# A change to a kernel

A Trainium2 kernel in Tile for eight cores. Each change is traced through the code before it is run; then its result is given, and at the end why.

## The inputs

From the reference program:

~~~python
D_MODEL = 1024
BATCH = 1
SEQ = 256
DEPTH = 2
POOL_WINDOWS = (2, 4, 8, 16)
POOL_GROUPS = len(POOL_WINDOWS)
POOL_GROUP_DIM = D_MODEL // POOL_GROUPS
POOL_WIDTH = POOL_GROUPS * POOL_GROUP_DIM
ATTN_GROUPS = ((128, 1), (512, 4), (2048, 16))
HEADS_PER_GROUP = 4
N_HEADS = HEADS_PER_GROUP * len(ATTN_GROUPS)
HEAD_DIM = D_MODEL // 8
ATTN_WIDTH = N_HEADS * HEAD_DIM
ATTN_OUT = HEADS_PER_GROUP * HEAD_DIM
Q_BLOCK = 64
NEG_INF = -1e30
N_BUCKETS = 32
MAX_DISTANCE = 1024
D_FF = ((8 * D_MODEL // 3 + 255) // 256) * 256
CONV_WIDTH = 3
EPS = 1e-6
SPLITS = [int(s) for s in np.cumsum([POOL_WIDTH, ATTN_WIDTH, ATTN_WIDTH, ATTN_WIDTH, D_MODEL])]
IN_WIDTH = POOL_WIDTH + 3 * ATTN_WIDTH + 2 * D_MODEL
kernel_name = "hybrid_pool_dilated_attn_convffn_encoder"
_drawn_inputs = setup_float32
def setup_float32(seed: int = 0) -> dict:
    key = jax.random.key(0)
    ks = jax.random.split(key, 16)
    f32 = jnp.float32
    def nrm(k, shape, scale):
        return jax.random.normal(k, shape, f32) * scale
    return {
        "x": nrm(ks[0], (BATCH, SEQ, D_MODEL), 1.0),
        "w_in": nrm(ks[1], (DEPTH, D_MODEL, IN_WIDTH), D_MODEL ** -0.5),
        "w_pool": nrm(ks[2], (DEPTH, POOL_GROUPS, POOL_GROUP_DIM, POOL_GROUP_DIM), POOL_GROUP_DIM ** -0.5),
        "pool_scale": 1.0 + nrm(ks[3], (DEPTH, POOL_WIDTH), 0.02),
        "w_a": nrm(ks[4], (DEPTH, POOL_WIDTH, D_MODEL), POOL_WIDTH ** -0.5),
        "w_b": nrm(ks[5], (DEPTH, ATTN_OUT, D_MODEL), ATTN_OUT ** -0.5),
        "w_o": nrm(ks[6], (DEPTH, D_MODEL, D_MODEL), D_MODEL ** -0.5),
        "norm1": 1.0 + nrm(ks[7], (DEPTH, D_MODEL), 0.02),
        "norm2": 1.0 + nrm(ks[8], (DEPTH, D_MODEL), 0.02),
        "w_up": nrm(ks[9], (DEPTH, D_MODEL, 2 * D_FF), D_MODEL ** -0.5),
        "conv_w": nrm(ks[10], (DEPTH, CONV_WIDTH, D_FF), CONV_WIDTH ** -0.5),
        "conv_b": nrm(ks[11], (DEPTH, D_FF), 0.01),
        "w_down": nrm(ks[12], (DEPTH, D_FF, D_MODEL), D_FF ** -0.5),
        "rel_bias": nrm(ks[13], (N_BUCKETS, N_HEADS), 0.2),
        "norm_f": 1.0 + nrm(ks[14], (D_MODEL,), 0.02),
    }
def setup_float32(seed=0):
    import zlib
    import numpy as np
    out = dict(_drawn_inputs(seed))
    spreads = {}
    factors = {'pool_scale': 4.464,
     'norm1': 3.899,
     'norm2': 2.82,
     'conv_b': 8.0,
     'rel_bias': 3.55,
     'norm_f': 2.887}
    for name, (base, spread) in spreads.items():
        noise = np.random.default_rng([zlib.crc32(name.encode()), seed]).standard_normal(out[name].shape)
        drawn = base * np.exp(spread * noise) if base else spread * noise
        out[name] = __import__('jax').numpy.asarray(drawn.astype(out[name].dtype))
    for name, factor in factors.items():
        out[name] = (out[name] * factor).astype(out[name].dtype)
    return out
def setup_inputs():
    return {k: jnp.asarray(v).astype(jnp.bfloat16) for k, v in setup_float32(0).items()}
~~~

## The kernel

This version passes the check below. Lines that stand in the diff are not repeated here, as marked.

~~~python
import numpy as np
import ml_dtypes
import concourse.bass as bass
from concourse import mybir
A = mybir.ActivationFunctionType
OP = mybir.AluOpType
AX = mybir.AxisListType
BF = mybir.dt.bfloat16
F32 = mybir.dt.float32
GROUPS = [list(range(8))]
P = 128
S = 256
D = 1024
DFF = 2816
FC = DFF // 8
FT = [(0, 128), (128, 128), (256, 96)]
NEG = -1.0e30
EPS = 1e-6
ALL8 = ("core_a", "core_b", "hbm")
WINDOWS = (2, 4, 8, 16)
def input_shard_spec():
    return {
        "w_pool": (None, ("core_a", "core_b"), None, "hbm"),
        "pool_scale": (None, ALL8),
        "w_a": (None, None, ALL8),
        "w_b": (None, None, ALL8),
        "w_o": (None, ALL8, None),
        "w_down": (None, ALL8, None),
        "conv_w": (None, None, ALL8),
        "conv_b": (None, ALL8),
    }
def _buckets(rel):
    n = -rel
    half = 16
    ret = (n < 0).astype(np.int32) * half
    n = np.abs(n)
    max_exact = 8
    large = max_exact + (np.log(np.maximum(n, 1) / max_exact)
                         / np.log(1024 / max_exact) * (half - max_exact)).astype(np.int32)
    large = np.minimum(large, half - 1)
    return (ret + np.where(n < max_exact, n, large)).astype(np.int32)
def _onehot():
    out = np.zeros((2, 33, 4, 256), np.float32)
    x = np.arange(255) - 127
    for p in range(2):
        ds = [2 * x - p, 2 * x + 1 - p, 2 * x, 2 * x]
        ok = [np.abs(ds[0]) <= 64, np.abs(ds[1]) <= 64, ds[2] % 4 == 0, ds[3] % 16 == 0]
        for b in range(4):
            bk = np.where(ok[b], _buckets(ds[b]), 32)
            out[p, bk, b, np.arange(255)] = 1.0
            out[p, 32, b, 255] = 1.0
    return out.astype(ml_dtypes.bfloat16)
def _pool_mats():
    perm = np.concatenate([np.arange(0, S, 2), np.arange(1, S, 2)])
    out = np.zeros((4, S, S), np.float32)
    i = np.arange(S)
    for g, w in enumerate(WINDOWS):
        lo = np.clip(i - w // 2, 0, S)
        hi = np.clip(i - w // 2 + w, 0, S)
        t = np.zeros((S, S), np.float32)
        for r in range(S):
            t[lo[r]:hi[r], r] = 1.0 / (hi[r] - lo[r])
            t[r, r] -= 1.0
        out[g] = t[perm][:, perm]
    return out.astype(ml_dtypes.bfloat16)
def kernel(tc, ins, outs):
    nc = tc.nc
    out = outs[0]
    ident_np = np.eye(P, dtype=np.float32).astype(ml_dtypes.bfloat16)
    c_id = nc.inline_tensor(ident_np, name="c_id")
    c_anti = nc.inline_tensor(np.ascontiguousarray(ident_np[::-1]), name="c_anti")
    c_hot = nc.inline_tensor(_onehot(), name="c_hot")
    c_pool = nc.inline_tensor(_pool_mats(), name="c_pool")
# ... lines 74 to 79 stand in the diff
        tc.sbuf_pool(name="wt", bufs=1) as wp,
        tc.sbuf_pool(name="sb", bufs=1) as sb,
        tc.sbuf_pool(name="tmp", bufs=2) as tmp,
        tc.sbuf_pool(name="xb", bufs=2) as xb,
        tc.psum_pool(name="ps", bufs=8) as pp,
        tc.tile_pool(name="dr", bufs=1, space=bass.MemoryType.DRAM) as drp,
# ... lines 86 to 170 stand in the diff
            for b in range(2):
                blk = b2 * 2 + b
                g = max(0, blk - 1)
# ... lines 174 to 195 stand in the diff
                nc.tensor.matmul(pt[:, j * P:(j + 1) * P], xf[:, j, k * P:(k + 1) * P], diag[:, j, :], start=True, stop=True)
# ... lines 197 to 278 stand in the diff
            ssum = tmp.tile([P, 1], F32, name="ssum")
            nc.scalar.activation(pr[:], lg[:], A.Exp, bias=nmx[:], accum_out=ssum[:])
            rsum = tmp.tile([P, 1], F32, name="rsum")
            nc.vector.reciprocal(rsum[:], ssum[:])
            dg = tmp.tile([P, P], BF, name="dg")
# ... lines 284 to 300 stand in the diff
            pT = tmp.tile([P, 4, P], BF, name="pT")
            nc.vector.tensor_copy(pT[:], pt[:].rearrange("p (b t) -> p b t", b=4))
            zp = ps()
            for j in range(2):
                for ct in range(2):
                    nc.tensor.matmul(zp[:, j * P:(j + 1) * P], us[:, ct, j * P:(j + 1) * P], WPO[l][:, ct, :], start=(ct == 0), stop=(ct == 1))
            zs = tmp.tile([P, 2, P], BF, name="zs")
            nc.scalar.copy(zs[:], zp[:, 0:256].rearrange("p (c t) -> p c t", c=2))
            po = ps()
            for b in range(4):
                nc.tensor.matmul(po[:, 0:P], vv[:, b, :], pT[:, b, :], start=(b == 0), stop=(b == 3))
            at = tmp.tile([P, P], BF, name="at")
            nc.vector.tensor_copy(at[:], po[:, 0:P])
            po2 = ps()
# ... lines 315 to 391 stand in the diff
            eng.dma_start(out=ov[two].rearrange("a i d -> i a d"), in_=fin[:, 4 * two:4 * two + 4, :])
~~~

## The check

Each version is built for the chip and then run in the instruction-level simulator with its race detector on. The run must end, and the outputs must be finite and agree with the reference within bounds. A version can fail by a data race, a semaphore race, a deadlock, NaN or inf, wrong values, a read of memory that it has not written, or a refusal by the build. The simulator fills memory that was never written with NaN and refuses most reads of bytes that still belong to an earlier tile. Tile gives a tile its slot at its first write; tiles of one tag take their slots in the order in which the code first writes them, while other ready work may be reordered; a deadlock over slots is found when the kernel is built.

## Change 1, to the kernel above

~~~diff
--- before.py
+++ after.py
@@ -74,6 +74,7 @@
     spid = nc.sync.partition_id()
     sh = nc.sync.snap(spid // 2)
     sp = nc.sync.snap(spid % 2)
+    vp = nc.vector.snap(nc.vector.partition_id() % 2)
     tpid = nc.tensor.partition_id()
     tp1 = nc.tensor.snap(tpid % 2)
     with (
@@ -86,85 +87,83 @@
     ):
         def ps(dt=F32, n=512):
             return pp.tile([P, n], dt, name="ps", tag="ps")
+        gates = {}
+        def gate_on(ins, key):
+            if key and key in gates:
+                tc.add_manual_dep(ins.ins, gates[key], mybir.DependencyInfo(mybir.DependencyClass.Sync, mybir.DependencyReason.DATA), reason="load window")
+            return ins
         ident = wp.tile([P, P], BF, name="ident")
+        anti = wp.tile([P, P], BF, name="anti")
+        rb = wp.tile([33, 3], BF, name="rb")
+        hot = wp.tile([33, 4, 256], BF, name="hot")
+        xf = sb.tile([P, 2, D], BF, name="xf")
+        sm = sb.tile([42, P], BF, name="sm")
+        cwt = sb.tile([8, FC], BF, name="cwt")
+        xo = sb.tile([32, D], BF, name="xo")
+        nc.vector.memset(rb[:], NEG)
+        for j in range(2):
+            nc.sync.dma_start(out=xf[64 * j:64 * j + 64], in_=ins["x"][0].rearrange("(q i two) d -> q i two d", two=2, q=2)[j])
         nc.sync.dma_start(out=ident[:], in_=c_id[:, :])
-        xf = sb.tile([P, 2, D], BF, name="xf")
-        nc.sync.dma_start(out=xf[:], in_=ins["x"][0].rearrange("(i two) d -> i two d", two=2))
-        rb = wp.tile([33, 3], BF, name="rb")
-        nc.vector.memset(rb[:], NEG)
-        for g in range(3):
-            nc.scalar.dma_start(out=rb[0:32, g:g + 1], in_=ins["rel_bias"][:, bass.ds((nc.scalar.partition_id() // 2) + 4 * g, 1)])
-        hot = wp.tile([33, 4, 256], BF, name="hot")
-        nc.sync.dma_start(out=hot[:], in_=c_hot[:, :, :, :].rearrange("a k b x -> k a b x")[:, bass.ds(sp, 1), :, :].rearrange("k a b x -> k (a b) x"))
-        anti = wp.tile([P, P], BF, name="anti")
-        nc.sync.dma_start(out=anti[:], in_=c_anti[:, :])
-        vec = wp.tile([P, 5, 8], BF, name="vec")
-        for l in range(2):
-            nc.scalar.dma_start(out=vec[:, l, :], in_=ins["norm1"][l].rearrange("(k p) -> p k", p=P))
-        for l in range(2):
-            nc.scalar.dma_start(out=vec[:, 2 + l, :], in_=ins["norm2"][l].rearrange("(k p) -> p k", p=P))
-        nc.scalar.dma_start(out=vec[:, 4, :], in_=ins["norm_f"][:].rearrange("(k p) -> p k", p=P))
-        gv = wp.tile([P, 5, 8], F32, name="gv")
-        nc.vector.tensor_copy(gv[:], vec[:])
         WI = [wp.tile([P, 8, 13 * P], BF, name="wi0", tag="wi"), None]
         CQ0, CQ1, CQ2, CK1, CK2, CK0, CV1, CV2, CV0, CU, CGP, CGA = [i * P for i in (0, 1, 2, 3, 4, 5, 6, 7, 8, 9, 11, 12)]
         WPO = [wp.tile([P, 2, P], BF, name=f"wpo{l}") for l in range(2)]
-        PSC = wp.tile([P, 2], BF, name="psc")
-        PSCF = wp.tile([P, 2], F32, name="pscf")
         WA = [wp.tile([P, 8, P], BF, name=f"wa{l}") for l in range(2)]
         WB = [wp.tile([P, 4, P], BF, name=f"wb{l}") for l in range(2)]
         WO = [wp.tile([P, D], BF, name=f"wo{l}") for l in range(2)]
         WU = [wp.tile([P, 8, 2, FC], BF, name=f"wu{l}") for l in range(2)]
         WD = [wp.tile([P, 3, D], BF, name=f"wd{l}") for l in range(2)]
-        CW = [wp.tile([P, 3, 4], F32, name=f"cw{l}") for l in range(2)]
-        CWB = [wp.tile([P, 3, 4], BF, name=f"cwb{l}") for l in range(2)]
         tmat = wp.tile([P, 2, S], BF, name="tmat")
-        def load_win(l, cols, off, width=P):
-            nc.sync.dma_start(
+        def load_win(l, cols, off, width=P, gate=None):
+            gate_on(nc.sync.dma_start(
                 out=WI[l][:, :, cols:cols + width],
-                in_=ins["w_in"][l].rearrange("(k p) f -> p k f", p=P)[:, :, bass.ds(off, width)])
-        def load_in(l):
+                in_=ins["w_in"][l].rearrange("(k p) f -> p k f", p=P)[:, :, bass.ds(off, width)]), gate)
+        def load_qkv(l, lo, hi, gate=None):
             for c, base in ((CQ0, 1024), (CQ1, 1536), (CQ2, 2048), (CK1, 3072), (CK2, 3584), (CK0, 2560),
-                            (CV1, 4608), (CV2, 5120), (CV0, 4096)):
-                load_win(l, c, sh * P + base)
-            load_win(l, CU, sh * 256, 256)
-            if l == 0:
-                nc.sync.dma_start(out=tmat[:], in_=c_pool[:, :, :].rearrange("g (j p) t -> p g j t", p=P)[:, bass.ds(sh, 1), :, :].rearrange("p g j t -> p (g j) t"))
-            nc.sync.dma_start(out=WPO[l][:], in_=ins["w_pool"][l, 0].rearrange("(j p) d -> p j d", p=P))
-            load_win(l, CGP, spid * P + 5632)
-            load_win(l, CGA, spid * P + 6656)
-        def load_mid(l):
-            nc.sync.dma_start(out=WA[l][:], in_=ins["w_a"][l].rearrange("(k p) f -> p k f", p=P))
-            nc.sync.dma_start(out=WB[l][:], in_=ins["w_b"][l].rearrange("(k p) f -> p k f", p=P))
-            nc.sync.dma_start(out=WO[l][:], in_=ins["w_o"][l])
-        def load_ffn(l):
-            for j in range(2):
-                nc.sync.dma_start(out=WU[l][:, :, j, :],
-                                  in_=ins["w_up"][l].rearrange("(k p) f -> p k f", p=P)[:, :, bass.ds(spid * FC + j * DFF, FC)])
+                            (CV1, 4608), (CV2, 5120), (CV0, 4096))[lo:hi]:
+                load_win(l, c, sh * P + base, gate=gate)
+        def load_pool(l, gate=None):
+            load_win(l, CU, sh * 256, 256, gate=gate)
+            gate_on(nc.sync.dma_start(out=WPO[l][:], in_=ins["w_pool"][l, 0].rearrange("(j p) d -> p j d", p=P)), gate)
+        def load_gates(l, gate=None):
+            load_win(l, CGP, spid * P + 5632, gate=gate)
+            load_win(l, CGA, spid * P + 6656, gate=gate)
+        def load_mid(l, gate=None):
+            gate_on(nc.sync.dma_start(out=WA[l][:], in_=ins["w_a"][l].rearrange("(k p) f -> p k f", p=P)), gate)
+            gate_on(nc.sync.dma_start(out=WB[l][:], in_=ins["w_b"][l].rearrange("(k p) f -> p k f", p=P)), gate)
+            gate_on(nc.sync.dma_start(out=WO[l][:], in_=ins["w_o"][l]), gate)
+        def load_up(l, j, gate=None):
+            gate_on(nc.sync.dma_start(out=WU[l][:, :, j, :],
+                                      in_=ins["w_up"][l].rearrange("(k p) f -> p k f", p=P)[:, :, bass.ds(spid * FC + j * DFF, FC)]), gate)
+        def load_down(l, gate=None):
             for i, (o, n) in enumerate(FT):
-                nc.sync.dma_start(out=WD[l][0:n, i, :], in_=ins["w_down"][l, o:o + n, :])
-        def load_small(l):
-            for i, (o, n) in enumerate(FT):
-                nc.scalar.dma_start(out=CWB[l][0:n, i, 0:3], in_=ins["conv_w"][l, :, o:o + n].rearrange("w p -> p w"))
-                nc.scalar.dma_start(out=CWB[l][0:n, i, 3:4], in_=ins["conv_b"][l, o:o + n].rearrange("(p one) -> p one", one=1))
-                nc.vector.tensor_copy(CW[l][0:n, i, :], CWB[l][0:n, i, :])
-        load_in(0)
-        nc.scalar.dma_start(out=PSC[:], in_=ins["pool_scale"][:, :].rearrange("l p -> p l"))
-        nc.vector.tensor_copy(PSCF[:], PSC[:])
-        xo = sb.tile([32, D], BF, name="xo")
+                gate_on(nc.sync.dma_start(out=WD[l][0:n, i, :], in_=ins["w_down"][l, o:o + n, :]), gate)
+        load_qkv(0, 0, 1)
+        for g in range(3):
+            nc.sync.dma_start(out=rb[0:32, g:g + 1], in_=ins["rel_bias"][:, bass.ds(sh + 4 * g, 1)])
+        nc.sync.dma_start(out=hot[:], in_=c_hot[:, :, :, :].rearrange("a k b x -> k a b x")[:, bass.ds(sp, 1), :, :].rearrange("k a b x -> k (a b) x"))
+        nc.sync.dma_start(out=anti[:], in_=c_anti[:, :])
+        for i, nm in enumerate(("norm1", "norm2")):
+            nc.sync.dma_start(out=sm[16 * i:16 * i + 16, :], in_=ins[nm][:, :].rearrange("l (k p) -> (l k) p", p=P))
+        nc.sync.dma_start(out=sm[32:40, :], in_=ins["norm_f"][:].rearrange("(k p) -> k p", p=P))
+        nc.sync.dma_start(out=sm[40:42, :], in_=ins["pool_scale"][:, :])
+        load_qkv(0, 1, 6)
+        nc.sync.dma_start(out=cwt[0:6, :], in_=ins["conv_w"][:, :, :].rearrange("l w f -> (l w) f"))
+        nc.sync.dma_start(out=cwt[6:8, :], in_=ins["conv_b"][:, :])
         nc.sync.dma_start(out=xo[:], in_=ins["x"][0].rearrange("(a i two) d -> two a i d", two=2, a=4)[bass.ds(nc.sync.snap(spid // 4), 1), bass.ds(nc.sync.snap(spid % 4), 1), :, :].rearrange("o q i d -> (o q i) d"))
-        load_small(0)
-        load_small(1)
+        load_qkv(0, 6, 9)
+        load_pool(0)
+        nc.sync.dma_start(out=tmat[:], in_=c_pool[:, :, :].rearrange("g (j p) t -> p g j t", p=P)[:, bass.ds(sh, 1), :, :].rearrange("p g j t -> p (g j) t"))
+        load_gates(0)
         load_mid(0)
-        load_ffn(0)
-        WI[1] = wp.tile([P, 8, 13 * P], BF, name="wi1", tag="wi")
-        load_in(1)
-        load_mid(1)
-        load_ffn(1)
         ones = wp.tile([P, P], BF, name="ones")
         nc.vector.memset(ones[:], 1.0)
+        one32 = wp.tile([P, 1], F32, name="one32")
+        nc.vector.memset(one32[:], 1.0)
         eps = wp.tile([P, 1], F32, name="eps")
         nc.vector.memset(eps[:], EPS)
+        scr = wp.tile([P, 1], F32, name="scr")
+        def preload(func):
+            nc.scalar.activation(scr[:], eps[:], func)
         tv = sb.tile([1, 4, 256], BF, name="tv")
         for b2 in range(2):
             pt = ps()
@@ -174,22 +173,32 @@
                 nc.tensor.matmul(pt[0:1, b * 256:(b + 1) * 256], rb[:, g:g + 1], hot[:, blk, :], start=True, stop=True)
             nc.vector.tensor_copy(tv[:, 2 * b2:2 * b2 + 2, :], pt[0:1, :].rearrange("o (b x) -> o b x", b=2))
         tvd = drp.tile([1, 1024], BF, name="tvd")
-        nc.sync.dma_start(out=tvd[:], in_=tv[:].rearrange("o b x -> o (b x)"))
+        nc.gpsimd.dma_start(out=tvd[:], in_=tv[:].rearrange("o b x -> o (b x)"))
         hank = wp.tile([P, 4, P], BF, name="hank")
         base = tvd[:]
         hsrc = bass.AP(tensor=base.tensor, offset=base.offset, ap=[[1, P], [256, 4], [1, P]])
-        nc.sync.dma_start(out=hank[:], in_=hsrc)
+        nc.gpsimd.dma_start(out=hank[:], in_=hsrc)
+        gv = wp.tile([P, 42], F32, name="gv")
+        pt = ps(BF, 1024)
+        nc.tensor.transpose(pt[:, 0:42], sm[:], ident[0:42, 0:42])
+        nc.vector.tensor_copy(gv[:], pt[:, 0:42])
+        cw = wp.tile([P, 3, 8], F32, name="cw")
+        pt = ps(BF, 1024)
+        for i, (o, n) in enumerate(FT):
+            nc.tensor.transpose(pt[0:n, i * 8:(i + 1) * 8], cwt[:, o:o + n], ident[0:8, 0:8])
+            nc.vector.tensor_copy(cw[0:n, i, :], pt[0:n, i * 8:(i + 1) * 8])
         xg0 = sb.tile([P, 2, 8, P], BF, name="xg0")
         diag = sb.tile([P, 2, P], BF, name="diag")
         ssq = sb.tile([P, 2], F32, name="ssq")
-        junk = sb.tile([P, D], BF, name="junk")
+        junk = sb.tile([P, 2, D], BF, name="junk")
         rs = sb.tile([P, 2], F32, name="rs0")
-        for j in range(2):
-            nc.scalar.activation(junk[:], xf[:, j, :], A.Square, accum_out=ssq[:, j:j + 1])
+        nc.scalar.activation(junk[:, 0, :], xf[:, 0, :], A.Square, accum_out=ssq[:, 0:1])
+        nc.vector.scalar_tensor_tensor(junk[:, 1, :], xf[:, 1, :], 1.0, xf[:, 1, :], OP.mult, OP.mult, accum_out=ssq[:, 1:2])
         nc.scalar.activation(rs[:], ssq[:], A.Sqrt, scale=1.0 / D, bias=eps[:])
         nc.vector.reciprocal(rs[:], rs[:])
         for j in range(2):
             nc.vector.tensor_scalar(diag[:, j, :], ident[:], rs[:, j:j + 1], None, OP.mult)
+        preload(A.Tanh)
         for k in range(8):
             pt = ps()
             for j in range(2):
@@ -197,82 +206,107 @@
             dst = xg0[:, :, k, :]
             src = pt[:, 0:256].rearrange("p (j t) -> p j t", j=2)
             if k % 2 == 0:
-                nc.vector.tensor_scalar(dst, src, gv[:, 0, k:k + 1], None, OP.mult)
+                nc.vector.tensor_scalar(dst, src, gv[:, k:k + 1], None, OP.mult)
             else:
-                nc.scalar.activation(dst, src, A.Copy, scale=gv[:, 0, k:k + 1])
+                nc.scalar.activation(dst, src, A.Copy, scale=gv[:, k:k + 1])
         h = sb.tile([P, 256], F32, name="h0")
-        for hb in range(2):
-            pt = ps(BF, 1024)
-            for m in range(4):
-                k = hb * 4 + m
-                nc.tensor.transpose(pt[:, m * 32:(m + 1) * 32], xo[:, k * P:(k + 1) * P], ident[0:32, 0:32])
-            nc.vector.tensor_copy(h[:, hb * P:(hb + 1) * P], pt[:, 0:P])
-        def broadcast(name, src, shape, pat, kind):
-            dst = (sb if name == "fin" else xb).tile(shape, BF, name=name, tag=name[:2])
-            with tc.collective(replica_groups=GROUPS, shared_outs=[dst[:]], sems=1) as cc:
-                (recv,) = cc.sems
-                inc = cc.remote_dma_broadcast_einops(dst[:], src[:], remote_sem=recv, **{kind: pat})
-                cc.wait_inc(recv, inc, acquire=[dst[:]])
-            return dst
-        def reduce_and_norm(tag, part, h, scale, gi):
-            rc = broadcast(f"rc{tag}", part, [P, 8, 256], "R p S f -> S p R f", "rearrange")
-            acc = ps()
-            for r in range(8):
-                nc.tensor.matmul(acc[:, 0:256], ident[:], rc[:, r, :], start=(r == 0), stop=(r == 7))
+        pt = ps(BF, 1024)
+        for k in range(8):
+            nc.tensor.transpose(pt[:, k * 32:(k + 1) * 32], xo[:, k * P:(k + 1) * P], ident[0:32, 0:32])
+        nc.vector.tensor_copy(h[:], pt[:, 0:256])
+        def exchange(name, pieces, kind, pat):
+            dsts = [xb.tile(shape, dt, name=f"{name}{i}", tag=f"{name[:2]}{i}") for i, (shape, dt, _) in enumerate(pieces)]
+            with tc.collective(replica_groups=GROUPS, shared_outs=[d[:] for d in dsts], sems=len(pieces)) as cc:
+                for i, (_, _, fn) in enumerate(pieces):
+                    inc = cc.remote_dma_broadcast_einops(dsts[i][:], fn(), remote_sem=cc.sems[i], **{kind: pat})
+                    cc.wait_inc(cc.sems[i], inc, acquire=[dsts[i][:]])
+            return dsts
+        def residual_norm(tag, parts, h, scale, gi, key, final=False):
+            rcs = exchange(f"rc{tag}", [([P, 8, P], BF, (lambda i=i: parts[i][:].rearrange("p s m t -> p s (m t)"))) for i in range(2)],
+                           "rearrange", "R p S f -> S p R f")
             hn = sb.tile([P, 256], F32, name=f"h{tag}")
-            nc.vector.scalar_tensor_tensor(hn[:], acc[:, 0:256], scale, h[:], OP.mult, OP.add)
             sq = tmp.tile([P, 256], BF, name="sq")
-            nc.scalar.activation(sq[:], hn[:], A.Square)
-            hg = tmp.tile([P, 256], F32, name="hg")
-            nc.vector.tensor_tensor(hg[:].rearrange("p (m t) -> p m t", t=32), hn[:].rearrange("p (m t) -> p m t", t=32),
-                                    gv[:, gi, :].unsqueeze(2).broadcast_to([P, 8, 32]), OP.mult)
+            xs = tmp.tile([P, 2, P], F32 if final else BF, name=f"xs{int(final)}")
             sps = ps()
+            preload(A.Sqrt)
+            for i in range(2):
+                sl = slice(i * P, (i + 1) * P)
+                acc = ps()
+                for r in range(8):
+                    mm = nc.tensor.matmul(acc[:, 0:P], ident[:], rcs[i][:, r, :], start=(r == 0), stop=(r == 7))
+                    if i == 0 and r == 0:
+                        gates[key] = mm.ins.name
+                nc.vector.scalar_tensor_tensor(hn[:, sl], acc[:, 0:P], scale, h[:, sl], OP.mult, OP.add)
+                nc.vector.tensor_tensor(xs[:, i, :].rearrange("p (m t) -> p m t", t=32), hn[:, sl].rearrange("p (m t) -> p m t", t=32),
+                                        gv[:, gi * 8 + 4 * i:gi * 8 + 4 * i + 4].unsqueeze(2).broadcast_to([P, 4, 32]), OP.mult)
+                nc.scalar.activation(sq[:, sl], hn[:, sl], A.Square)
             for m in range(8):
                 nc.tensor.matmul(sps[:, 0:32], ones[:], sq[:, m * 32:(m + 1) * 32], start=(m == 0), stop=(m == 7))
             r_ = tmp.tile([P, 32], F32, name="r_")
             nc.scalar.activation(r_[:], sps[:, 0:32], A.Sqrt, scale=1.0 / D, bias=eps[:])
             nc.vector.reciprocal(r_[:], r_[:])
-            xs = tmp.tile([P, 256], BF, name="xs")
-            nc.vector.tensor_tensor(xs[:].rearrange("p (m t) -> p m t", t=32), hg[:].rearrange("p (m t) -> p m t", t=32),
-                                    r_[:].unsqueeze(1).broadcast_to([P, 8, 32]), OP.mult)
-            return hn, xs
+            if final:
+                return xs, r_
+            pc = [([P, 8, P], BF, (lambda i=i: xs[:, i, :])) for i in range(2)] + [([P, 8, 32], F32, lambda: r_[:])]
+            xr = exchange(f"xr{tag}", pc, "repeat", "R p f -> S p R f")
+            full = lambda k: xr[k // 4][:].rearrange("p r (m t) -> p r m t", t=32)[:, :, k % 4, :]
+            return hn, full, xr, xr[2][:].rearrange("p r t -> p (r t)")
         def partial_out(tag, mms):
-            part = xb.tile([P, 8, 8, 32], BF, name=f"part{tag}", tag="part")
-            for mp in range(4):
-                pt = ps()
-                for i in range(2):
-                    mms(pt[:, i * 256:(i + 1) * 256], mp * 2 + i)
-                for i in range(2):
-                    m = mp * 2 + i
-                    dst = part[:, :, m, :]
-                    src = pt[:, i * 256:(i + 1) * 256].rearrange("p (s t) -> p s t", t=32)
-                    if i == 0:
+            parts = []
+            for hb in range(2):
+                part = xb.tile([P, 8, 4, 32], BF, name=f"part{tag}{hb}", tag=f"part{hb}")
+                for i in range(4):
+                    pt = ps()
+                    mms(pt[:, 0:256], hb * 4 + i)
+                    dst = part[:, :, i, :]
+                    src = pt[:, 0:256].rearrange("p (s t) -> p s t", t=32)
+                    if i % 2 == 0:
                         nc.vector.tensor_copy(dst, src)
                     else:
                         nc.scalar.copy(dst, src)
-            return part
-        def mixer(l, xc, full, h):
+                parts.append(part)
+            return parts
+        def mixer(l, xc, full, rs, h):
             wi = WI[l]
-            def proj_T(dst_ps, col, rhs_of, k8=8):
+            par = lambda k: xc[:, bass.ds(tp1, 1), k, :].rearrange("p o t -> p (o t)")
+            def proj_T(dst_ps, col, rhs_of):
                 for k in range(8):
                     nc.tensor.matmul(dst_ps, wi[:, k, col:col + P], rhs_of(k), start=(k == 0), stop=(k == 7))
-            par = lambda k: xc[:, bass.ds(tp1, 1), k, :].rearrange("p o t -> p (o t)")
+            scale = float(P) ** -0.5
             qT = tmp.tile([P, 3, P], BF, name="qT")
             kT = tmp.tile([P, 4, P], BF, name="kT")
+            if rs is not None:
+                rsc = tmp.tile([P, 2], F32, name="rsc")
+                prs = ps()
+                for j in range(2):
+                    nc.tensor.matmul(prs[:, j:j + 1], rs[0:1, j * P:(j + 1) * P], one32[0:1, :], start=True, stop=True)
+                nc.vector.tensor_copy(rsc[:], prs[:, 0:2])
+                rsp = tmp.tile([P, P], F32, name="rsp")
+                nc.vector.tensor_copy(rsp[:], rs.rearrange("p (j t) -> p j t", j=2)[:, bass.ds(vp, 1), :].rearrange("p j t -> p (j t)"))
+                rscp = tmp.tile([P, 1], F32, name="rscp")
+                nc.vector.tensor_copy(rscp[:], rsc[:, bass.ds(vp, 1)])
             pq = ps()
             for g, c in enumerate((CQ0, CQ1, CQ2)):
                 proj_T(pq[:, g * P:(g + 1) * P], c, par)
-            nc.scalar.activation(qT[:], pq[:, 0:384].rearrange("p (g t) -> p g t", g=3), A.Copy, scale=float(P) ** -0.5)
+            qv = pq[:, 0:384].rearrange("p (g t) -> p g t", g=3)
+            if rs is None:
+                nc.scalar.activation(qT[:], qv, A.Copy, scale=scale)
+            else:
+                nc.vector.scalar_tensor_tensor(qT[:], qv, scale, rsp[:].unsqueeze(1).broadcast_to([P, 3, P]), OP.mult, OP.mult)
             pk = ps()
             proj_T(pk[:, 256:384], CK1, par)
             proj_T(pk[:, 384:512], CK2, par)
             proj_T(pk[:, 0:256], CK0, full)
-            nc.vector.tensor_copy(kT[:], pk[:].rearrange("p (g t) -> p g t", g=4))
+            if rs is None:
+                nc.vector.tensor_copy(kT[:], pk[:].rearrange("p (g t) -> p g t", g=4))
+            else:
+                nc.vector.tensor_tensor(kT[:, 2:4, :], pk[:, 256:512].rearrange("p (g t) -> p g t", g=2), rsp[:].unsqueeze(1).broadcast_to([P, 2, P]), OP.mult)
+                nc.vector.tensor_tensor(kT[:, 0:2, :], pk[:, 0:256].rearrange("p (g t) -> p g t", g=2), rs.rearrange("p (g t) -> p g t", g=2), OP.mult)
             lg = ps()
             nc.tensor.matmul(lg[:], anti[:], hank[:].rearrange("p b x -> p (b x)"), start=True, stop=False)
-            nc.tensor.matmul(lg[:, 0:256], qT[:, 0, :], kT[:, 0:2, :].rearrange("p g t -> p (g t)"), start=False, stop=False)
             nc.tensor.matmul(lg[:, 256:384], qT[:, 1, :], kT[:, 2, :], start=False, stop=False)
-            nc.tensor.matmul(lg[:, 384:512], qT[:, 2, :], kT[:, 3, :], start=False, stop=True)
+            nc.tensor.matmul(lg[:, 384:512], qT[:, 2, :], kT[:, 3, :], start=False, stop=False)
+            nc.tensor.matmul(lg[:, 0:256], qT[:, 0, :], kT[:, 0:2, :].rearrange("p g t -> p (g t)"), start=False, stop=True)
             nmx = tmp.tile([P, 1], F32, name="nmx")
             nc.vector.reduce_max(nmx[:], lg[:], axis=AX.X, negate=True)
             pr = tmp.tile([P, 512], BF, name="pr")
@@ -284,17 +318,25 @@
             nc.vector.tensor_scalar(dg[:], ident[:], rsum[:], None, OP.mult)
             vv = tmp.tile([P, 4, P], BF, name="vv")
             pv = ps()
+            for j in range(2):
+                for k in range(8):
+                    nc.tensor.matmul(pv[:, j * P:(j + 1) * P], xc[:, j, k, :], wi[:, k, CV0:CV0 + P], start=(k == 0), stop=(k == 7))
             for k in range(8):
                 nc.tensor.matmul(pv[:, 256:512], par(k), wi[:, k, CV1:CV1 + 256], start=(k == 0), stop=(k == 7))
-            for j in range(2):
-                for k in range(8):
-                    nc.tensor.matmul(pv[:, j * P:(j + 1) * P], xc[:, j, k, :], wi[:, k, CV0:CV0 + P], start=(k == 0), stop=(k == 7))
-            nc.vector.tensor_copy(vv[:], pv[:].rearrange("p (g t) -> p g t", g=4))
+            if rs is None:
+                nc.scalar.copy(vv[:], pv[:].rearrange("p (g t) -> p g t", g=4))
+            else:
+                for j in range(2):
+                    nc.scalar.activation(vv[:, j, :], pv[:, j * P:(j + 1) * P], A.Copy, scale=rsc[:, j:j + 1])
+                nc.scalar.activation(vv[:, 2:4, :], pv[:, 256:512].rearrange("p (g t) -> p g t", g=2), A.Copy, scale=rscp[:])
             us = tmp.tile([P, 2, 256], BF, name="us")
             pu = ps()
             for j in range(2):
                 proj_T(pu[:, j * 256:(j + 1) * 256], CU + j * P, full)
-            nc.scalar.copy(us[:], pu[:].rearrange("p (j c) -> p j c", j=2))
+            if rs is None:
+                nc.scalar.copy(us[:], pu[:].rearrange("p (j c) -> p j c", j=2))
+            else:
+                nc.vector.tensor_tensor(us[:], pu[:].rearrange("p (j c) -> p j c", j=2), rs.unsqueeze(1).broadcast_to([P, 2, 256]), OP.mult)
             pt = ps()
             for b in range(4):
                 nc.tensor.matmul(pt[:, b * P:(b + 1) * P], pr[:, b * P:(b + 1) * P], dg[:], start=True, stop=True)
@@ -315,77 +357,113 @@
             for j in range(2):
                 nc.tensor.matmul(po2[:, 0:256], zs[:, j, :], tmat[:, j, :], start=(j == 0), stop=(j == 1))
             pot = tmp.tile([P, 256], BF, name="pot")
-            nc.scalar.activation(pot[:], po2[:, 0:256], A.Copy, scale=PSCF[:, l:l + 1])
-            ag_a = broadcast(f"aa{l}", at, [P, 8, P], "R p f -> S p R f", "repeat")
-            ag_p = broadcast(f"ap{l}", pot, [P, 8, 256], "R p f -> S p R f", "repeat")
+            nc.scalar.activation(pot[:], po2[:, 0:256], A.Copy, scale=gv[:, 40 + l:41 + l])
+            ag_a, ag_p = exchange(f"ap{l}", [([P, 8, P], BF, lambda: at[:]), ([P, 8, 256], BF, lambda: pot[:])], "repeat", "R p f -> S p R f")
             tg = tmp.tile([P, 2, 256], BF, name="tg")
             pg = ps()
             for i, c in enumerate((CGP, CGA)):
                 proj_T(pg[:, i * 256:(i + 1) * 256], c, full)
-            nc.scalar.activation(tg[:], pg[:].rearrange("p (j c) -> p j c", j=2), A.Tanh, scale=0.5)
+            gin = pg[:].rearrange("p (j c) -> p j c", j=2)
+            if rs is not None:
+                tgf = tmp.tile([P, 2, 256], BF, name="tgf")
+                nc.vector.tensor_tensor(tgf[:], gin, rs.unsqueeze(1).broadcast_to([P, 2, 256]), OP.mult)
+                gin = tgf[:]
+            nc.scalar.activation(tg[:], gin, A.Tanh, scale=0.5)
             yb = ps()
             for hh in range(4):
-                nc.tensor.matmul(yb[:, 0:256], WB[l][:, hh, :], ag_a[:, 2 * hh:2 * hh + 2, :].rearrange("p r t -> p (r t)"), start=(hh == 0), stop=(hh == 3))
+                mm = nc.tensor.matmul(yb[:, 0:256], WB[l][:, hh, :], ag_a[:, 2 * hh:2 * hh + 2, :].rearrange("p r t -> p (r t)"), start=(hh == 0), stop=(hh == 3))
             t2 = tmp.tile([P, 256], BF, name="t2")
             nc.vector.scalar_tensor_tensor(t2[:], tg[:, 1, :], 1.0, yb[:, 0:256], OP.add, OP.mult)
             ya = ps()
             for k in range(8):
-                nc.tensor.matmul(ya[:, 0:256], WA[l][:, k, :], ag_p[:, k, :], start=(k == 0), stop=(k == 7))
+                mm = nc.tensor.matmul(ya[:, 0:256], WA[l][:, k, :], ag_p[:, k, :], start=(k == 0), stop=(k == 7))
+                if k == 0:
+                    gates[f"mid{l}"] = mm.ins.name
             t1 = tmp.tile([P, 256], BF, name="t1")
             nc.vector.scalar_tensor_tensor(t1[:], tg[:, 0, :], 1.0, ya[:, 0:256], OP.add, OP.mult)
             mg = tmp.tile([P, 256], BF, name="mg")
             nc.vector.tensor_tensor(mg[:], t1[:], t2[:], OP.add)
-            part = partial_out(f"m{l}", lambda dst, m: nc.tensor.matmul(dst, WO[l][:, m * P:(m + 1) * P], mg[:], start=True, stop=True))
-            return reduce_and_norm(f"m{l}", part[:].rearrange("p s m t -> p s (m t)"), h, 0.5, 2 + l)
-        def ffn(l, xg, h):
-            acts = []
+            parts = partial_out(f"m{l}", lambda dst, m: nc.tensor.matmul(dst, WO[l][:, m * P:(m + 1) * P], mg[:], start=True, stop=True))
+            return residual_norm(f"m{l}", parts, h, 0.5, 2 + l, f"rsm{l}")
+        def ffn(l, full, rs, h):
+            pas, pgs, acts = [], [], []
+            preload(A.Gelu_apprx_tanh)
             for i, (o, n) in enumerate(FT):
-                pa = ps()
-                for j in range(2):
-                    for k in range(8):
-                        nc.tensor.matmul(pa[0:n, j * 256:(j + 1) * 256], WU[l][:, k, j, o:o + n], xg[:, :, k, :], start=(k == 0), stop=(k == 7))
-                cw = CW[l]
-                w0, w1, w2, cb = (cw[0:n, i, q:q + 1] for q in range(4))
+                pas.append(ps())
+            for kh in range(2):
+                for i, (o, n) in enumerate(FT):
+                    for k in range(4 * kh, 4 * kh + 4):
+                        mm = nc.tensor.matmul(pas[i][0:n, 0:256], WU[l][:, k, 0, o:o + n], full(k), start=(k == 0), stop=(k == 7))
+                        if k == 0 and i == 0:
+                            gates[f"up{l}"] = mm.ins.name
+            ges = []
+            for i, (o, n) in enumerate(FT):
+                pg = ps()
+                for k in range(8):
+                    nc.tensor.matmul(pg[0:n, 0:256], WU[l][:, k, 1, o:o + n], full(k), start=(k == 0), stop=(k == 7))
+                pgs.append(pg)
+                pa = pas[i]
+                w0, w1, w2, cb = (cw[0:n, i, q:q + 1] for q in (3 * l, 3 * l + 1, 3 * l + 2, 6 + l))
                 asb = tmp.tile([P, 256], BF, name="asb")
-                nc.scalar.copy(asb[0:n, :], pa[0:n, 0:256])
+                nc.vector.tensor_tensor(asb[0:n, :], pa[0:n, 0:256], rs[0:n, :], OP.mult)
                 cv = tmp.tile([P, 256], F32, name="cv")
-                nc.vector.tensor_scalar(cv[0:n, :], pa[0:n, 0:256], w1, cb, OP.mult, OP.add)
+                nc.scalar.activation(cv[0:n, :], asb[0:n, :], A.Identity, scale=w1, bias=cb)
                 E, O = 0, P
                 nc.vector.scalar_tensor_tensor(cv[0:n, 0:P], asb[0:n, O:O + P], w2, cv[0:n, 0:P], OP.mult, OP.add)
                 nc.vector.scalar_tensor_tensor(cv[0:n, P:256], asb[0:n, E:E + P], w0, cv[0:n, P:256], OP.mult, OP.add)
                 nc.vector.scalar_tensor_tensor(cv[0:n, 1:P], asb[0:n, O:O + P - 1], w0, cv[0:n, 1:P], OP.mult, OP.add)
                 nc.vector.scalar_tensor_tensor(cv[0:n, P:255], asb[0:n, E + 1:E + P], w2, cv[0:n, P:255], OP.mult, OP.add)
-                ge = tmp.tile([P, 256], BF, name="ge")
+                ge = tmp.tile([P, 256], BF, name="ge", bufs=3)
                 nc.scalar.activation(ge[0:n, :], cv[0:n, :], A.Gelu_apprx_tanh)
+                ges.append(ge)
+            for i, (o, n) in enumerate(FT):
+                pgr = tmp.tile([P, 256], BF, name="pgr")
+                nc.vector.tensor_tensor(pgr[0:n, :], pgs[i][0:n, 0:256], rs[0:n, :], OP.mult)
                 ac = sb.tile([P, 256], BF, name=f"ac{l}{i}")
-                nc.vector.tensor_tensor(ac[0:n, :], ge[0:n, :], pa[0:n, 256:512], OP.mult)
+                nc.vector.tensor_tensor(ac[0:n, :], ges[i][0:n, :], pgr[0:n, :], OP.mult)
                 acts.append(ac)
             def mms(dst, m):
                 for i, (o, n) in enumerate(FT):
                     nc.tensor.matmul(dst, WD[l][0:n, i, m * P:(m + 1) * P], acts[i][0:n, :], start=(i == 0), stop=(i == 2))
-            part = partial_out(f"f{l}", mms)
-            return reduce_and_norm(f"f{l}", part[:].rearrange("p s m t -> p s (m t)"), h, 1.0, (1 if l == 0 else 4))
-        for l in range(2):
-            if l == 0:
-                h, xs = mixer(0, xg0, lambda k: xg0[:, :, k, :], h)
-            else:
-                xc = sb.tile([P, 2, 8, P], BF, name="xc")
-                for j in range(2):
-                    src = xg[:, 4 * j:4 * j + 4, :, :].rearrange("p r m t -> p m r t")
-                    dst = xc[:, j, :, :].rearrange("p m (r t) -> p m r t", t=32)
-                    (nc.vector.tensor_copy if j == 0 else nc.scalar.copy)(dst, src)
-                h, xs = mixer(1, xc, lambda k: xg[:, :, k, :], h)
-            xr = broadcast(f"xm{l}", xs, [P, 8, 256], "R p f -> S p R f", "repeat")
-            h, xs = ffn(l, xr[:].rearrange("p r (m t) -> p r m t", t=32), h)
-            if l == 0:
-                xr = broadcast(f"xf{l}", xs, [P, 8, 256], "R p f -> S p R f", "repeat")
-                xg = xr[:].rearrange("p r (m t) -> p r m t", t=32)
+            parts = partial_out(f"f{l}", mms)
+            return residual_norm(f"f{l}", parts, h, 1.0, (1 if l == 0 else 4), f"rsf{l}", final=(l == 1))
+        h, full, xr, rs = mixer(0, xg0, lambda k: xg0[:, :, k, :], None, h)
+        load_up(0, 0, "mid0")
+        load_up(0, 1, "rsm0")
+        h, full, xr, rs = ffn(0, full, rs, h)
+        load_down(0, "up0")
+        WI[1] = wp.tile([P, 8, 13 * P], BF, name="wi1", tag="wi")
+        load_qkv(1, 0, 5, "up0")
+        load_qkv(1, 5, 6, "rsf0")
+        load_qkv(1, 6, 9, "in1")
+        load_pool(1, "in1")
+        load_gates(1, "in1")
+        xc = sb.tile([P, 2, 8, P], BF, name="xc")
+        for i in range(2):
+            for j in range(2):
+                src = xr[i][:, 4 * j:4 * j + 4, :].rearrange("p r (m t) -> p m r t", t=32)
+                dst = xc[:, j, 4 * i:4 * i + 4, :].rearrange("p m (r t) -> p m r t", t=32)
+                cp = nc.vector.tensor_copy(dst, src)
+                if i == 1 and j == 0:
+                    gates["in1"] = cp.ins.name
+        load_mid(1, "in1")
+        h, full, xr, rs = mixer(1, xc, full, rs, h)
+        load_up(1, 0, "mid1")
+        load_up(1, 1, "rsm1")
+        xs, r_ = ffn(1, full, rs, h)
+        load_down(1, "up1")
+        xn = sb.tile([P, 8, 32], BF, name="xn")
+        nc.vector.tensor_tensor(xn[:], xs[:].rearrange("p i (m t) -> p (i m) t", t=32), r_[:].unsqueeze(1).broadcast_to([P, 8, 32]), OP.mult)
         po = ps(BF, 1024)
         for m in range(8):
-            nc.tensor.transpose(po[0:32, m * P:(m + 1) * P], xs[:, m * 32:(m + 1) * 32], ident[:])
+            nc.tensor.transpose(po[0:32, m * P:(m + 1) * P], xn[:, m, :], ident[:])
         on = sb.tile([32, D], BF, name="on")
-        nc.vector.tensor_copy(on[:], po[0:32, :])
-        fin = broadcast("fin", on, [32, 8, D], "R p f -> S p R f", "repeat")
+        nc.vector.tensor_copy(on[:, 0:512], po[0:32, 0:512])
+        nc.scalar.copy(on[:, 512:1024], po[0:32, 512:1024])
+        fin = sb.tile([32, 8, D], BF, name="fin")
+        with tc.collective(replica_groups=GROUPS, shared_outs=[fin[:]], sems=1) as cc:
+            inc = cc.remote_dma_broadcast_einops(fin[:], on[:], remote_sem=cc.sems[0], repeat="R p f -> S p R f")
+            cc.wait_inc(cc.sems[0], inc, acquire=[fin[:]])
         ov = out[0].rearrange("(a i two) d -> two a i d", two=2, a=4)
         for two in range(2):
             eng = nc.sync if two == 0 else nc.scalar
~~~

### Trace

1. Hunks in order.
- Header: adds `vp`, a vector-engine register holding partition parity.
- Loads: adds `gates`/`gate_on`; replaces `vec`, `PSC`, `CWB` with packed `sm` [42,128] and `cwt` [8,352]; splits `load_ffn` into `load_up` and `load_down`; layer 0 keeps `load_qkv`, `load_pool`, `load_gates` and `load_mid` up front; adds `one32` and `scr`.
- Setup: `tvd`/`hank` DMAs move to gpsimd; `gv` and `cw` come from transposes; `junk` becomes [128,2,1024].
- Collectives: `exchange` carries several pieces, one semaphore each; tags `rc0/1`, `xr0..2`, `ap0/1`, `part0/1`.
- `residual_norm`, mixer and ffn: the normaliser `rs` is sent separately and applied after the projections.
- Driver: loads for each stage are placed around the `mixer` and `ffn` calls.

2. Do the packed vectors index correctly? Rows of `sm`: norm1 is 0–15, norm2 16–31, norm_f 32–39, pool_scale 40–41. All 42 are written before the transpose. The reads are `gv[:, k:k + 1]` for k 0–7, `gi * 8 + 4 * i` with gi = 2 (16), 1 (8), 3 (24) and 4 (32), and `gv[:, 40 + l:41 + l]`. They agree. `cwt` rows 0–5 are (l w) and 6–7 the bias; `3 * l`… and `6 + l` match. Transpose outputs hold 42 and 8 elements, unit step and even counts, so the two-slot write of 2-byte transposes, as the Trainium skill's PSUM page describes it, lands them in place.

3. Is the deferred scale applied along the right axis? `rs` is [128, 256], ordered (r t), the order of `full(k)`. q, k, u and the gates hold tokens in the free dim and multiply by `rs` or `rsp`. `vv` holds tokens on partitions and uses `rsc`, built by `rs[0:1, j*P:(j+1)*P]` against `one32[0:1, :]`: K=1, output [128,1]. The second `start=True` in `prs` clears bits only, and column 0 is already finished. The new vector operands take one PSUM input each. The values agree algebraically.

4. Do the PSUM slots suffice? In ffn, three `pas` and three `pgs` are live: 6 of the 8 `ps` banks. The `pas` loops leave groups open across i, for k 0–3 and then 4–7, but each group has its own bank, so no `start` clears another's bits. In `residual_norm` the first-write order is acc0, acc1, sps, which is three banks. `ge` has `bufs=3` for three held tiles, and `asb`, `cv` and `pgr` die within a trip or the next. No slot cycle appears here.

5. Can `exchange` mix increments? `sems=len(pieces)` with `cc.sems[i]` used once each for send and wait. Every core sends piece 0 before it waits for piece 0, then piece 1; both sources are local. Nothing waits in a circle in the printed lines. `rc0` and `rc1` have four uses over 2 slots, `xr` three uses; the earlier readers precede the reuse by whole layers.

6. Do the gate keys exist? `gate_on` acts only `if key and key in gates`. `mid0` and `rsm0` are set inside `mixer(0)`, before `load_up(0, …)`. `load_qkv(1, 6, 9, "in1")` runs before `gates["in1"] = cp.ins.name`, so it is simply ungated. A missing gate here costs timing only, since tile accesses carry their own dependencies. `up0` is set in `ffn(0)`, so a load using that key must be emitted after `ffn(0)`. That raises a question about `load_down`.

7. Who writes each weight before its first read? `WI[0]`, `WPO[0]`, `WA[0]`, `WB[0]`, `WO[0]` and `tmat`: loaded before `mixer(0)`. `WU[0]`: `load_up(0, 0, "mid0")` and `load_up(0, 1, "rsm0")` precede `ffn(0)`. `WI[1]`, `WPO[1]` and the mid weights precede `mixer(1)`; the shared `wi` slot is taken after `mixer(0)`'s reads, so it can be released. `WU[1]` precedes `ffn(1)`.

8. `WD[0]` differs. The only writes to it are in `load_down`, called here:
`h, full, xr, rs = ffn(0, full, rs, h)`
`load_down(0, "up0")`
Is the read of `WD` perhaps deferred past that call? `ffn` ends with `parts = partial_out(f"f{l}", mms)`, and `partial_out` calls `mms(pt[:, 0:256], hb * 4 + i)` at once. By hand: hb=0, i=0, m=0 issues `matmul(dst, WD[0][0:128, 0, 0:128], acts[0][0:128, :])`, then FT 1, then FT 2 with n=96. hb=1, i=3, m=7 reads columns 896–1023. All 8×3 = 24 reads are traced before `load_down(0, …)` is even called.

9. Does an earlier line write `WD[0]`? The old `load_ffn(0)`, which stood before the layer loop, is removed, and no memset of `WD` is printed. The tile is only created by `wp.tile([P, 3, D], BF, name=f"wd{l}")`. Could dependency tracking turn the later DMA into a producer? RAW/WAR/WAW follow the order of tracing: the matmul reads first, so the later DMA is a write after a read and must follow it. The gate `up0` also places the DMA after ffn's first up matmul, which does not put it ahead of the down matmuls. The read therefore sees an unwritten tile on every schedule. Layer 1 repeats it: `load_down(1, "up1")` follows `ffn(1)`.

10. The category has some doubt. A tile takes its slot at its first write, and here the first access is a read: the builder may object to an unallocated tile, or find the read needing a slot that only a later, dependent write provides. If it builds, the bytes read hold NaN fill or another tile's data. The cause in every case is a read of memory never written.

11. Remaining places. The `lg` order change keeps the full-bank `start=True` matmul first, and the later ones accumulate. The `hank` pair on gpsimd still passes through `tvd`. `xc` is filled by four `tensor_copy` calls covering all j and k. The final `xn`, `on` and `fin` are written in full before use. No second fault stands out.

12. Weighing: the premature read of `WD[0]` in `ffn(0)` is certain on every schedule and comes before the layer-1 copy of the same fault. The forecast is failure as a read of never-written memory, with a build refusal or a slot deadlock as lesser alternatives.

Verdict before the run: it reads memory that it has not written, or goes out of bounds (chance of passing: 3 in 100).

### Result

The version read memory that it had not written, or went out of bounds.

~~~text
concourse.bass_interp.WorkerFailure: Worker process crashed during simulation: 1 (exit code 1), 2 (exit code 1), 3 (exit code 1), 4 (exit code 1), 5 (exit code 1), 6 (exit code 1), 7 (exit code 1), 8 (exit code 1)
Worker 1 raised RuntimeError: Attempt to read data for sbuf tensor wd0_140 (id: 25) accessed memory that's uninitialized
(The other workers' errors are in this exception's `raised`, and on stderr.)
~~~

## Trying a fix

Steps 8 and 9 found this fault: `wd0_140` is `WD[0]`, read as uninitialized on all eight workers. A repair has to trace `load_down` before `partial_out`, yet after `gates[f"up{l}"]` is set; inside `ffn`, before `ges = []`, serves both layers.

~~~diff
--- before.py
+++ after.py
@@ -397,4 +397,5 @@
                         if k == 0 and i == 0:
                             gates[f"up{l}"] = mm.ins.name
+            load_down(l, f"up{l}")
             ges = []
             for i, (o, n) in enumerate(FT):
@@ -432,5 +433,4 @@
         load_up(0, 1, "rsm0")
         h, full, xr, rs = ffn(0, full, rs, h)
-        load_down(0, "up0")
         WI[1] = wp.tile([P, 8, 13 * P], BF, name="wi1", tag="wi")
         load_qkv(1, 0, 5, "up0")
@@ -452,5 +452,4 @@
         load_up(1, 1, "rsm1")
         xs, r_ = ffn(1, full, rs, h)
-        load_down(1, "up1")
         xn = sb.tile([P, 8, 32], BF, name="xn")
         nc.vector.tensor_tensor(xn[:], xs[:].rearrange("p i (m t) -> p (i m) t", t=32), r_[:].unsqueeze(1).broadcast_to([P, 8, 32]), OP.mult)
~~~

Each layer's three `WD` DMAs are now traced before its 24 down reads, so those reads wait for them. The gate is a first up matmul whose own weights are queued earlier, so no circle arises. No tile or byte is added. The remaining risk is a second fault in the rewritten exchanges, deferred scale or slot use that the stop at `wd0_140` hid; the code shows none. Chance of passing: 85 in 100.

The patched version passed the check.

The run confirms that loading inside `ffn` before `ges = []` cures the fault for both layers; the patched version was not run on a chip. "on all eight workers" reads too much: eight crashed, worker 1's error alone is printed. The "yet after" requirement serves only to keep the gate. Three `"in1"` calls, `load_qkv(1, 6, 9, "in1")`, `load_pool(1, "in1")` and `load_gates(1, "in1")`, seven DMAs in all, are still traced before their key is set, so they are ungated; this leaves their data dependencies intact.

## Why change 1 failed

Tile takes its dependencies from the order of the code, so a load traced after a read becomes a write after it. The code and that tracing order give the rule. Before the change, `load_ffn(0)` and `load_ffn(1)` stood ahead of the layer loop.

A chip would be harmed too: nothing puts the weights into SBUF before the down matmuls, which would multiply leftover bytes (not run).

The trace in hindsight. The forecast was right, and steps 8 and 9 decided it. Recounted, 8 outputs times 3 `FT` pieces give 24, and the last column range 896–1023 holds.

Step 5 is false in "the earlier readers precede the reuse by whole layers": the counts of uses hold, but reuse comes two uses of the tag later, at most one layer on. The same step has each core wait between its sends, but `cc.wait_inc` by default executes nothing; later accesses of the acquired buffer wait for the count. Its conclusion that nothing waits in a circle stands.

Step 6 is false in "so a load using that key must be emitted after `ffn(0)`": the load need only be emitted after the gate matmul, which stands inside `ffn(0)`, and the patched version emits it there.

The result settles the doubt of step 10: the kernel was built, and the simulator refused the read. Step 11's scan for a second fault agrees with the pass of the patched version, which leaves those lines unchanged.

To carry over. When a prefetch is split up and its calls are moved around functions that trace their own reads, check for each weight tile that the load is emitted before the first matmul reading it; a dependency on an earlier gate instruction does not move a load ahead of reads already traced.
